# A change to a kernel

A Trainium2 kernel in Tile for eight cores. Each change is traced through the code before it is run; then its result is given, and at the end why.

## The inputs

From the reference program:

~~~python
D_MODEL = 1024
BATCH = 1
SEQ = 1024
DEPTH = 1
ATTN_HEADS = 8
HEAD_DIM = 64
KV_GROUPS = 2
HEADS_PER_GROUP = ATTN_HEADS // KV_GROUPS
ATTN_DIM = ATTN_HEADS * HEAD_DIM
KV_DIM = KV_GROUPS * HEAD_DIM
N_NSA_BRANCHES = 3
CMP_BLOCK = 32
CMP_STRIDE = 16
CMP_HIDDEN = 2 * HEAD_DIM
SLC_BLOCK = 64
N_SELECT = 16
WINDOW = 512
Q_BLOCK = 64
FORCE_BONUS = 1000.0
RWKV_HEADS = 8
RWKV_HEAD_DIM = 64
RWKV_DIM = RWKV_HEADS * RWKV_HEAD_DIM
W_LORA = 64
A_LORA = 64
G_LORA = 128
RWKV_MIX_DIM = 3 * RWKV_DIM + W_LORA + A_LORA + G_LORA
N_BRANCHES = 2
D_FF = 4 * D_MODEL
NSA_DIM = ATTN_DIM + 6 * KV_DIM + N_NSA_BRANCHES * ATTN_HEADS
PROJ_DIM = NSA_DIM + RWKV_MIX_DIM + N_BRANCHES * D_MODEL
RMS_EPS = 1e-6
GN_EPS = 64e-5
NEG_INF = -1e30
kernel_name = "nsa_rwkv7_gated_hybrid"
~~~

The reference program's inputs, by name, type and shape, before any split over the cores:

~~~text
x: bfloat16 [1, 1024, 1024]
mix_norm: bfloat16 [1, 1024]
w_in: bfloat16 [1, 1024, 5144]
q_gain: bfloat16 [1, 64]
k_gain: bfloat16 [1, 3, 64]
cmp_pos: bfloat16 [1, 2, 32, 64]
cmp_w1: bfloat16 [1, 2, 2048, 128]
cmp_w2: bfloat16 [1, 2, 128, 64]
w_attn_branch: bfloat16 [1, 512, 1024]
tok_mix: bfloat16 [1, 1792]
w0: bfloat16 [1, 512]
w_lora_up: bfloat16 [1, 64, 512]
a0: bfloat16 [1, 512]
a_lora_up: bfloat16 [1, 64, 512]
g_lora_up: bfloat16 [1, 128, 512]
k_k: bfloat16 [1, 512]
k_a: bfloat16 [1, 512]
r_k: bfloat16 [1, 8, 64]
ln_x_w: bfloat16 [1, 512]
ln_x_b: bfloat16 [1, 512]
w_rwkv_branch: bfloat16 [1, 512, 1024]
w_out: bfloat16 [1, 1024, 1024]
ffn_norm: bfloat16 [1, 1024]
w_ffn_up: bfloat16 [1, 1024, 4096]
w_ffn_down: bfloat16 [1, 4096, 1024]
~~~

## The kernel

This version passes the check below. Parts that the changes do not touch are left out, as marked.

~~~python
import contextlib
import math
import ml_dtypes
import numpy as np
import concourse.bass as bass
from concourse import mybir
ALL = ("core_a", "core_b", "hbm")
F32 = mybir.dt.float32
BF16 = mybir.dt.bfloat16
F16 = mybir.dt.float16
ACT = mybir.ActivationFunctionType
ALU = mybir.AluOpType
AX = mybir.AxisListType
GROUP = [list(range(8))]
NEG = -1.0e30
DECAY = math.exp(-0.5)
SMALL_M = -1.0e7
def input_shard_spec():
    return {
        "x": (None, ALL, None),
        "w_lora_up": (None, None, ALL),
        "a_lora_up": (None, None, ALL),
# ... lines 23 to 30 left out
    }
def _constants():
    i = np.arange(128)
    t, s = np.meshgrid(i, i)
# ... lines 35 to 72 left out
def kernel(tc, ins, outs):
    nc = tc.nc
    out = outs[0]
    PE, V, A, G, SY = nc.tensor, nc.vector, nc.scalar, nc.gpsimd, nc.sync
    def mm(o, l, r, start=True, stop=True):
        PE.matmul(o, lhsT=l, rhs=r, start=start, stop=stop, skip_group_check=True)
    pid = nc.partition_id()
# ... lines 80 to 82 left out
    with st:
        cp = st.enter_context(tc.tile_pool(name="cp", bufs=1))
        bg = st.enter_context(tc.tile_pool(name="bg", bufs=5))
        ps2 = st.enter_context(tc.tile_pool(name="ps2", bufs=2, space=bass.MemoryType.PSUM))
        ps1 = st.enter_context(tc.tile_pool(name="ps1", bufs=3, space=bass.MemoryType.PSUM))
        pso = st.enter_context(tc.tile_pool(name="pso", bufs=1, space=bass.MemoryType.PSUM))
        wks = contextlib.ExitStack()
        wk = wks.enter_context(tc.tile_pool(name="wk", bufs=1))
        lnexp = []
        def PO(shape, dt=F32):
            return pso.tile(shape, dt, tag="po", name="po")
        def act0(inst):
            for e in lnexp:
                tc.add_manual_dep(inst.ins, e.ins.name,
                                  mybir.DependencyInfo(mybir.DependencyClass.NoSync, mybir.DependencyReason.DATA),
                                  reason="one table load")
            return inst
        def P1(shape, dt=F32):
            return ps1.tile(shape, dt, tag="p1", name="p1")
        def P2(shape, dt=F32):
            return ps2.tile(shape, dt, tag="p2", name="p2")
        def T(name, shape, dt, pool=None):
            return (pool or cp).tile(shape, dt, name=name)
# ... lines 106 to 109 left out
        pL = phL.enter_context(tc.tile_pool(name="phL", bufs=1, side="right"))
        p1p = ph1.enter_context(tc.tile_pool(name="ph1", bufs=1))
        xo = T("xo", [128, 1024], BF16)
        SY.dma_start(out=xo[:], in_=ins["x"][0])
        mnb = T("mnb", [128, 8], BF16)
        A.dma_start(out=mnb[:], in_=ins["mix_norm"][0].rearrange("(k p) -> p k", p=128))
        cst = T("cst", [128, cdata.shape[1]], BF16)
        A.dma_start(out=cst[:, 0:256], in_=ctab[:, 0:256])
        lw = T("lw", [128, 64], BF16)
        A.dma_start(out=lw[0:64, :], in_=ins["w_lora_up"][0])
        A.dma_start(out=lw[64:128, :], in_=ins["a_lora_up"][0])
        lg = T("lg", [128, 64], BF16)
        A.dma_start(out=lg[:], in_=ins["g_lora_up"][0])
        def C(k):
            o, n = coff[k]
            return cst[:, o:o + n]
        mkt = T("mkt", [1, 8], F32)
        marks = []
        SYNC = mybir.DependencyInfo(mybir.DependencyClass.Sync, mybir.DependencyReason.DATA)
        def mark():
            trig = [i for i in nc.cur_bb.bb.instructions if "HostgenTrigger" in type(i).__name__ or "HostgenTrigger" in str(i)][-1]
            with tc.issue_after(trig):
                m = G.memset(mkt[:, len(marks):len(marks) + 1], 0.0)
            marks.append(m)
        def hold(dma):
            tc.add_manual_dep(dma.ins, marks[-1].ins.name, SYNC, reason="after the exchange")
        wv = w_in.rearrange("(kt p) c -> p kt c", p=128)
        wL = p1p.tile([128, 8, 256], BF16, name="wL", tag="wL")
# ... lines 138 to 141 left out
        SY.dma_start(out=wR[:, :, 192:256], in_=wv[:, :, bass.ds(pid * 64, 64)])
        def col(ap):
            return ap.rearrange("(p o) -> p o", o=1)
        lo64 = slice(0, 64)
        NV = 40
        vb = T("vb", [128, NV], BF16)
        vf = T("vf", [128, NV], F32)
# ... lines 149 to 160 left out
        epst = T("epst", [128, 4], F32)
        V.memset(epst[:, 0:1], 1e-6)
        V.memset(epst[:, 1:2], -0.5)
        V.memset(epst[:, 2:3], 8.0 * math.log(2.0))
        V.tensor_copy(out=mnf[:], in_=mnb[:])
        mu = ins["tok_mix"][0]
        lo64 = slice(0, 64)
        ld = G.dma_start
        ld(out=vb[lo64, 16:19], in_=mu[0:1536].rearrange("(j c) -> c j", c=512)[bass.ds(pid * 64, 64), :])
# ... lines 170 to 172 left out
        ld(out=vb[lo64, 28:29], in_=col(ins["r_k"][0].flatten()))
        def vec(j, r=slice(0, 128)):
            return vf[r, j:j + 1]
        def rsqrt(o, i):
            G.tensor_tensor(out=o, in0=i, in1=epst[0:i.shape[0], 1:2].to_broadcast(list(i.shape)), op=ALU.pow)
        identh = T("identh", [128, 128], F16)
        V.tensor_copy(out=identh[:], in_=C("ident"))
        onesh = T("onesh", [128, 128], F16)
        V.tensor_copy(out=onesh[:], in_=C("blockones"))
        ssq = T("ssq", [128, 2], F32)
        scr = p1p.tile([128, 1024], BF16, name="scr", tag="scr")
        A.activation(scr[:], xo[:], ACT.Square, accum_out=ssq[:, 0:1])
        V.tensor_scalar(out=ssq[:, 0:1], in0=ssq[:, 0:1], scalar1=1.0 / 1024, scalar2=1e-6, op0=ALU.mult, op1=ALU.add)
        rsqrt(ssq[:, 1:2], ssq[:, 0:1])
        dg = T("dg", [128, 128], F16, p1p)
        V.tensor_scalar(out=dg[:], in0=C("ident"), scalar1=ssq[:, 1:2], scalar2=None, op0=ALU.mult)
        uo = [T("uo%d" % h, [128, 4, 128], F16, p1p) for h in range(2)]
        wKV = T("wKV", [128, 8, 768], BF16, p1p)
        sqk_ = T("sqk_", [128, 256], F16, p1p)
        rsk = T("rsk", [128, 256], F32, p1p)
        gk = T("gk", [128, 2, 3, 128], F16, p1p)
        lo_ = T("lo_", [128, 2, 128], F16, p1p)
        kvR = T("kvR", [128, 8, 2, 3, 128], F16, pL)
        w1 = T("w1", [128, 32, 128], BF16, pL)
        wG = T("wG", [128, 8, 260], BF16, p1p)
        uT = [T("uT%d" % h, [128, 8, 4, 128], F16, p1p) for h in range(2)]
        for h in range(2):
# ... lines 200 to 202 left out
            V.tensor_tensor(out=uo[h][:], in0=pt[:], in1=mnf[:, 4 * h:4 * h + 4].unsqueeze(2).to_broadcast([128, 4, 128]), op=ALU.mult)
            with tc.collective(replica_groups=GROUP, shared_outs=[uT[h][:]], sems=1, stream="u%d" % h) as cc:
                (rv,) = cc.sems
                cc.remote_dma_broadcast_einops(uT[h][:], uo[h][:], remote_sem=rv, repeat="R p k t -> S p R k t")
                cc.wait_inc(rv, 16, acquire=[uT[h][:]])
        mark()
        V.tensor_copy(out=vb[64:128, 16:19], in_=vb[0:64, 16:19])
        V.tensor_copy(out=vb[64:128, 24:29], in_=vb[0:64, 24:29])
        V.tensor_copy(out=vb[64:128, 22:24], in_=vb[0:64, 22:24])
        V.tensor_copy(out=vf[:, 16:21], in_=vb[:, 16:21])
        V.tensor_copy(out=vf[:, 24:29], in_=vb[:, 24:29])
        V.tensor_copy(out=vf[:, 22:24], in_=vb[:, 22:24])
        V.tensor_copy(out=vf[:, 8:16], in_=vb[:, 8:16])
        V.tensor_scalar(out=vf[:, 29:34], in0=vb[:, 16:21], scalar1=-1.0, scalar2=1.0, op0=ALU.mult, op1=ALU.add)
        V.tensor_scalar(out=vf[:, 34:36], in0=vb[:, 24:26], scalar1=0.5, scalar2=None, op0=ALU.mult)
        V.tensor_scalar(out=vf[:, 36:37], in0=vb[:, 27:28], scalar1=0.5, scalar2=None, op0=ALU.mult)
        V.tensor_scalar(out=vf[:, 37:38], in0=vb[:, 27:28], scalar1=-0.5, scalar2=1.0, op0=ALU.mult, op1=ALU.add)
        V.tensor_scalar(out=vf[64:128, 38:39], in0=vb[64:128, 21:22], scalar1=0.125, scalar2=None, op0=ALU.mult)
# ... lines 221 to 226 left out
        lor = T("lor", [128, 2, 1026], F16, p1p)
        G.memset(lor[:, :, 0:2], 0.0)
        pl = P1([128, 2, 128])
        for j in range(2):
            for kt in range(8):
                mm(pl[:, j, :], wL[:, kt, 128 * j:128 * j + 128], uo[kt // 4][:, kt % 4, :], kt == 0, kt == 7)
        A.activation(lo_[:], pl[:], ACT.Copy)
        lview = lor[:, :, 2:1026].rearrange("p j (r t) -> p j r t", t=128)
        with tc.collective(replica_groups=GROUP, shared_outs=[lview], sems=1, stream="l") as cc:
            (rv,) = cc.sems
            cc.remote_dma_broadcast_einops(lview, lo_[:], remote_sem=rv, repeat="R p j t -> S p j R t")
            cc.wait_inc(rv, 16, acquire=[lview])
        def proj(c0):
            p = P2([128, 1024])
            for kh in range(2):
                for h in range(2):
                    for kt in range(4 * kh, 4 * kh + 4):
                        mm(p[:, 512 * h:512 * h + 512], wR[:, kt, c0:c0 + 128],
                           uT[kh][:, 4 * h:4 * h + 4, kt % 4, :], kt == 0, kt == 7)
            return p
# ... lines 247 to 250 left out
        for j, nm in ((1, "k"), (0, "r")):
            for h in range(2):
                A.activation(psh[nm][64 * h:64 * h + 64, 2:514], p[64 * j:64 * j + 64, 512 * h:512 * h + 512], ACT.Copy)
        q3 = [T("q%d" % b, [66, 1024], F16) for b in range(3)]
        p = proj(128)
        for h in range(2):
            A.activation(psh["v"][64 * h:64 * h + 64, 2:514], p[0:64, 512 * h:512 * h + 512], ACT.Copy)
        rq = slice(64, 128)
        sq = p1p.tile([128, 1024], F16, name="sqq", tag="scr")
        A.activation(sq[rq, :], p[rq, :], ACT.Square, scale=0.125)
        rs_t = p1p.tile([128, 1024], F32, name="rs_t", tag="wL")
# ... lines 262 to 266 left out
        V.scalar_tensor_tensor(out=q3[0][0:64, :], in0=p[rq, :], scalar=vec(38, rq),
                               in1=rs_t[rq, :], op0=ALU.mult, op1=ALU.mult)
# ... lines 269 to 276 left out
        for kt in range(8):
# ... lines 278 to 292 left out
        with tc.collective(replica_groups=GROUP, shared_outs=[kvR[:]], sems=1, stream="k") as cc:
            (rv,) = cc.sems
            cc.remote_dma_broadcast_einops(kvR[:], gk[:], remote_sem=rv, repeat="R p g a t -> S p R g a t")
            cc.wait_inc(rv, 16, acquire=[kvR[:]])
        mark()
        tail = False
        def wload(src, pool=None):
            t_ = (pool or bg).tile([128, 8, 1024], BF16, tag="big", name="big")
            d_ = SY.dma_start(out=t_[:], in_=src)
            if pool is None and not tail:
                hold(d_)
            return t_
        kt8 = lambda ap: ap.rearrange("(kt p) c -> p kt c", p=128)
        wab = bg.tile([128, 8, 1024], BF16, tag="big", name="big")
        hold(SY.dma_start(out=wab[:, 0:4, :], in_=kt8(ins["w_attn_branch"][0])))
        hold(SY.dma_start(out=wab[:, 4:8, :], in_=kt8(ins["w_rwkv_branch"][0])))
        wo = wload(kt8(ins["w_out"][0]))
        up_src = lambda j: kt8(ins["w_ffn_up"][0])[:, :, 1024 * j:1024 * j + 1024]
        dn_src = lambda j: kt8(ins["w_ffn_down"][0][1024 * j:1024 * j + 1024, :])
        wup = [wload(up_src(j)) for j in range(3)]
        ksT = T("ksT", [66, 1024], F16)
        kwT = T("kwT", [66, 1024], F16)
        kcT = T("kcT", [66, 64], F16)
# ... lines 316 to 318 left out
        for t_ in (ksT, kwT, kcT):
            G.memset(t_[64:66, :], 256.0)
        G.memset(kcT[0:64, :], 0.0)
        gv = nc.vector.partition_id() // 4
        own = lambda r, a_: kvR[r, :, bass.ds(gv, 1), a_, :].squeeze(2)
        t8 = lambda ap: ap.rearrange("p (r t) -> p r t", t=128)
        rkv_sel = []
        rkv_sel.append(lambda: V.tensor_copy(out=t8(kv[:]), in_=own(slice(0, 128), 1)))
# ... lines 327 to 329 left out
        mix = {}
# ... lines 331 to 343 left out
        V.tensor_scalar(out=rn[:], in0=pk[:], scalar1=1e-24, scalar2=None, op0=ALU.max)
# ... lines 345 to 347 left out
        for j in range(2):
# ... lines 349 to 351 left out
            lm.append(m)
        act0(A.activation(lm[0][0:64, :], lm[0][0:64, :], ACT.Tanh))
        act0(A.activation(lm[1][:], lm[1][:], ACT.Tanh, scale=0.5))
        V.tensor_scalar(out=lm[1][:], in0=lm[1][:], scalar1=0.5, scalar2=0.5, op0=ALU.mult, op1=ALU.add)
        sgs = T("sgs", [128, 8, 260], F16, p1p)
        gts = T("gts", [128, 8, 3], F32)
        for i in range(8):
            pt = P2([128, 260])
            for kt in range(8):
                mm(pt[:, 0:259], uT[kt // 4][:, i, kt % 4, :], wG[:, kt, 0:259], kt == 0, kt == 7)
            act0(A.activation(sgs[:, i, 0:259], pt[:, 0:259], ACT.Tanh, scale=0.5))
        V.tensor_scalar(out=sgs[:, :, 0:259], in0=sgs[:, :, 0:259], scalar1=0.5, scalar2=0.5, op0=ALU.mult, op1=ALU.add)
        V.tensor_copy(out=gts[:], in_=sgs[:, :, 256:259])
        sg = T("sg", [128, 8, 2, 128], F16)
        with tc.collective(replica_groups=GROUP, shared_outs=[sg[:]], sems=1, stream="g") as cc:
            (rv,) = cc.sems
            cc.remote_dma_broadcast_einops(sg[:], sgs[:, :, 0:256].rearrange("p i (b c) -> p i b c", b=2), remote_sem=rv,
                                           rearrange="R p S b c -> S p R b c")
            cc.wait_inc(rv, 16, acquire=[sg[:]])
        ph1.close()
        ph2 = contextlib.ExitStack()
        rk = ph2.enter_context(tc.tile_pool(name="rk", bufs=1, reuse_waits="tile"))
        pha = contextlib.ExitStack()
        ident = C("ident")
        def R(name, shape, dt):
            return rk.tile(shape, dt, name=name)
        rec = [T("rec%d" % b, [128, 8, 64], BF16) for b in range(2)]
        def a2a(dst, src, stream):
            with tc.collective(replica_groups=GROUP, shared_outs=[dst[:]], sems=1, stream=stream) as cc:
                (rv,) = cc.sems
                inc = cc.remote_dma_broadcast_einops(dst[:], src[:], remote_sem=rv, rearrange="R p S f -> S p R f")
                cc.wait_inc(rv, 16, acquire=[dst[:]])
        sgf = lambda b, ns: sg[:, ns.start // 128:ns.stop // 128, b, :]
        def branch(b, dst, pool):
            pt = pool([128, 4, 128], BF16)
            rv = rec[b][:].rearrange("p a b -> p (a b)")
            for k in range(4):
                PE.transpose(pt[:, k, :], rv[:, 128 * k:128 * k + 128], ident)
            yT = T("yT%d" % b, [128, 4, 128], BF16)
            V.tensor_copy(out=yT[:], in_=pt[:])
            for n in range(2):
                ns = slice(512 * n, 512 * n + 512)
                p = pool([128, 512])
                for k in range(4):
                    mm(p[:], yT[:, k, :], wab[:, 4 * b + k, ns], k == 0, k == 3)
                V.tensor_tensor(out=dst[:, ns].rearrange("p (r c) -> p r c", c=128),
                                in0=p[:].rearrange("p (r c) -> p r c", c=128), in1=sgf(b, ns), op=ALU.mult)
        gT = R("gT", [128, 8, 64], F32)
        pg = P1([128, 8, 64])
        for i in range(8):
            mm(pg[:, i, :], lm[1][:, i * 128:(i + 1) * 128], lg[:])
        A.activation(gT[:], pg[:], ACT.Copy)
        za, aa = R("zw", [128, 512], F32), R("za", [128, 512], F32)
        for j, dst in enumerate((za, aa)):
            pz = P1([128, 512])
            r = slice(64 * j, 64 * j + 64)
            for h in range(2):
                mm(pz[64 * h:64 * h + 64, :], lw[r, :], lm[0][r, 512 * h:512 * h + 512])
            A.activation(dst[:], pz[:], ACT.Tanh, scale=0.5, bias=vec(34 + j))
        ldc = za
        V.tensor_scalar(out=ldc[:], in0=za[:], scalar1=-0.5 * DECAY, scalar2=-0.5 * DECAY, op0=ALU.mult, op1=ALU.add)
        cm = R("cm", [128, 4, 128], F32)
        G.memset(cm[:], 1.0)
        G.memset(cm[:, :, 0:1], 0.0)
        L = rk.tile([128, 4, 128], F32, name="L", tag="t2")
        f2 = lambda t: t[:].rearrange("p a b -> p (a b)")
        V.tensor_tensor_scan(out=f2(L), data0=f2(cm), data1=ldc[:], initial=0.0, op0=ALU.mult, op1=ALU.add)
        lmid = R("lmid", [128, 4, 1], F32)
        V.tensor_copy(out=lmid[:], in_=L[:, :, 63:64])
        V.tensor_tensor(out=L[:], in0=L[:], in1=lmid[:].to_broadcast([128, 4, 128]), op=ALU.subtract)
        Lp = R("Lp", [128, 512], F32)
        V.tensor_tensor(out=Lp[:], in0=f2(L), in1=ldc[:], op=ALU.subtract)
        Ep, En, Em = rk.tile([128, 512], F32, name="Ep", tag="t0"), rk.tile([128, 512], F32, name="En", tag="t1"), Lp
        A.activation(Ep[:], f2(L), ACT.Exp)
        A.activation(En[:], f2(L), ACT.Exp, scale=-1.0)
        A.activation(Em[:], Lp[:], ACT.Exp)
        fc = R("fc", [128, 4], F32)
        lm2 = R("lm2", [128, 4], F32)
        G.memset(lm2[:], 0.0)
        V.tensor_copy(out=lm2[:, 0:3], in_=lmid[:, 1:4, 0])
        V.tensor_copy(out=lm2[0:64, 3:4], in_=lmid[64:128, 0, :])
        V.tensor_tensor(out=fc[:], in0=lm2[:], in1=L[:, :, 127], op=ALU.add)
        anc_a = A.activation(fc[:], fc[:], ACT.Exp)
        kk = rn
        V.scalar_tensor_tensor(out=kk[:], in0=mix["k"][:], scalar=vec(26), in1=rn[:], op0=ALU.mult, op1=ALU.mult)
        AR = R("AR", [128, 4, 2, 128], BF16)
        v3 = lambda t: t[:].rearrange("p (a b) -> p a b", a=4)
        V.scalar_tensor_tensor(out=AR[:, :, 0, :], in0=v3(kk), scalar=-1.0, in1=v3(Em), op0=ALU.mult, op1=ALU.mult)
        V.tensor_tensor(out=AR[:, :, 1, :], in0=v3(mix["r"]), in1=v3(Ep), op=ALU.mult)
        km = R("km", [128, 512], F32)
        V.tensor_scalar(out=km[:], in0=aa[:], scalar1=vec(36), scalar2=vec(37), op0=ALU.mult, op1=ALU.add)
        V.tensor_tensor(out=km[:], in0=km[:], in1=mix["k"][:], op=ALU.mult)
        sa = aa
        V.tensor_scalar(out=sa[:], in0=aa[:], scalar1=0.5, scalar2=0.5, op0=ALU.mult, op1=ALU.add)
        V.tensor_tensor(out=sa[:], in0=sa[:], in1=kk[:], op=ALU.mult)
        Bt = R("Bt", [128, 4, 128], BF16)
        V.tensor_tensor(out=f2(Bt), in0=sa[:], in1=En[:], op=ALU.mult)
        Kt = R("Kt", [128, 4, 128], BF16)
        V.tensor_tensor(out=f2(Kt), in0=km[:], in1=En[:], op=ALU.mult)
        rkb = R("rkb", [128, 4, 128], BF16)
        anc_v = V.scalar_tensor_tensor(out=f2(rkb), in0=km[:], scalar=vec(28), in1=mix["r"][:], op0=ALU.mult, op1=ALU.mult)
        vb16 = R("vb16", [128, 512], BF16)
        G.tensor_copy(out=vb16[:], in_=mix["v"][:])
        TM = {}
        for nm, src in (("K", lambda j: Kt[:, j, :]), ("B", lambda j: Bt[:, j, :]),
# ... lines 457 to 468 left out
        AAV = TM["AAV"]
# ... lines 470 to 473 left out
        V.tensor_copy(out=bon[:].rearrange("p h j -> p j h"), in_=pb[:].rearrange("p (j h) -> p j h", h=2))
        amask = C("amask").rearrange("p (a b) -> p a b", a=2)
        AM = R("AM", [128, 8, 4, 128], BF16)
# ... lines 477 to 487 left out
        X = rk.tile([128, 8, 128], F16, name="X")
        XT = rk.tile([128, 8, 128], F16, name="XT")
# ... lines 490 to 498 left out
        for l in range(1, 7):
            b = 1 << l
            Y1 = rk.tile([128, 8, 128], F16, name="Y1", tag="Y1", bufs=2)
# ... lines 502 to 528 left out
        V.tensor_copy(out=AAV[:, :, 1, :], in_=p[:])
        GH = R("GH", [128, 8, 2, 64], BF16)
# ... lines 531 to 543 left out
        PT = R("PT", [128, 4, 64], BF16)
        V.tensor_tensor(out=PT[:], in0=pP[:], in1=C("eye64").unsqueeze(1).to_broadcast([128, 4, 64]), op=ALU.add)
        fQ = R("fQ", [128, 4, 64], F32)
        V.tensor_tensor(out=fQ[:], in0=pQ[:], in1=fc[:].unsqueeze(2).to_broadcast([128, 4, 64]), op=ALU.mult)
        RG = R("RG", [128, 4, 128], BF16)
        V.tensor_tensor(out=RG[:], in0=pR[:], in1=AR[:, :, 1, :], op=ALU.add)
        Z = R("Z", [128, 4, 64], BF16)
# ... lines 551 to 566 left out
        G.tensor_tensor(out=wg[:], in0=gT[:], in1=row8(1), op=ALU.mult)
        bv = rk.tile([128, 8, 64], F32, name="bv", tag="t2")
        G.tensor_tensor(out=bv[:], in0=TM["V"][:], in1=bc(bon[:].rearrange("p h j -> p (h j)")), op=ALU.mult)
        G.tensor_tensor(out=bv[:], in0=bv[:], in1=row8(2), op=ALU.add)
        G.tensor_tensor(out=bv[:], in0=bv[:], in1=gT[:], op=ALU.mult)
        mean = R("mean", [128, 8], F32)
        yc = rk.tile([128, 8, 64], F32, name="yc", tag="t0")
# ... lines 574 to 586 left out
        ysq = rk.tile([128, 8, 64], F32, name="ysq", tag="t1")
        A.activation(ysq[:], yc[:], ACT.Square)
        var = R("var", [128, 8], F32)
        V.tensor_reduce(out=var[:], in_=ysq[:], axis=AX.X, op=ALU.add)
        V.tensor_scalar(out=var[:], in0=var[:], scalar1=1.0 / 64, scalar2=64e-5, op0=ALU.mult, op1=ALU.add)
        rsqrt(var[:], var[:])
        V.tensor_tensor(out=yc[:], in0=yc[:], in1=wg[:], op=ALU.mult)
        V.tensor_tensor(out=yc[:], in0=yc[:], in1=bc(var[:]), op=ALU.mult)
        ybb = R("ybb", [128, 8, 64], BF16)
        V.tensor_tensor(out=ybb[:], in0=yc[:], in1=bv[:], op=ALU.add)
# ... lines 597 to 647 left out
        at = pha.enter_context(tc.tile_pool(name="at", bufs=1, side="right", reuse_waits="tile"))
        mx = T("mx", [128, 3, 8], F32)
        q0 = q3[0]
        for i in range(8):
            qi = q0[0:64, i * 128:(i + 1) * 128]
            w = (i + 1) * 128
            p = P2([128, 1024])
            for n in range(0, w, 512):
                e = min(n + 512, w)
                mm(p[:, n:e], qi, ksT[0:64, n:e])
            mm(p[:, i * 128:w], ident, C("diag_qk"), False, True)
            V.tensor_reduce(out=mx[:, 1, i:i + 1], in_=p[:, 0:w], axis=AX.X, op=ALU.max)
            lo = max(0, i - 4)
            n0 = (i + 1 - lo)
            p = P2([128, 1024])
            for a0 in range(0, n0, 4):
                a1 = min(a0 + 4, n0)
                mm(p[:, a0 * 128:a1 * 128], qi, kwT[0:64, (lo + a0) * 128:(lo + a1) * 128])
            mm(p[:, (n0 - 1) * 128:n0 * 128], ident, C("diag_qk"), False, True)
            if i >= 4:
                mm(p[:, 0:128], ident, C("edge_qk"), False, True)
            V.tensor_reduce(out=mx[:, 2, i:i + 1], in_=p[:, 0:n0 * 128], axis=AX.X, op=ALU.max)
        p = PO([128, 8, 64])
        mm(p[:].rearrange("p a b -> p (a b)"), ident, C("cmp_qk"), True, False)
        for i in range(8):
            mm(p[:, i, :], q0[0:64, i * 128:(i + 1) * 128], kcT[0:64, :], False, i == 7)
        V.tensor_reduce(out=mx[:, 0, :], in_=p[:], axis=AX.X, op=ALU.max)
        V.tensor_scalar(out=mx[:], in0=mx[:], scalar1=SMALL_M, scalar2=-1.0 / 256, op0=ALU.max, op1=ALU.mult)
        m2 = T("m2", [128, 3, 8, 2], F16, at)
        V.tensor_copy(out=m2[:, :, :, 0], in_=mx[:])
        V.tensor_tensor(out=m2[:, :, :, 1], in0=mx[:], in1=m2[:, :, :, 0], op=ALU.subtract)
        for b in range(3):
            p = P2([128, 1024])
            for i in range(8):
                mm(p[64:66, i * 128:(i + 1) * 128], m2[:, b, i, :], identh[:])
            if b == 1:
                V.tensor_copy(out=q3[b][64:66, :], in_=p[64:66, :])
            else:
                A.activation(q3[b][64:66, :], p[64:66, :], ACT.Copy)
        ya = T("ya", [128, 8, 64], F32, at)
        yab = T("yab", [128, 8, 64], BF16)
        scl = T("scl", [128, 8], F32)
        for b in (0, 1, 2):
            pts = []
            if b == 0:
                p = P2([128, 1024])
                for n in range(2):
                    mm(p[0:64, 512 * n:512 * n + 512], kcT[:], q3[0][:, 512 * n:512 * n + 512])
                for i in range(8):
                    mm(p[0:64, 128 * i:128 * i + 128], C("cmp_qk")[:, 64 * i:64 * i + 64], ident, False, True)
                pt = at.tile([128, 1024], F16, name="ptc")
                A.activation(pt[0:63, :], p[0:63, :], ACT.Exp)
                pts.append((pt, 0))
            else:
                kT = ksT if b == 1 else kwT
                for j in range(8):
# ... lines 704 to 712 left out
                    pt = at.tile([128, (8 - j) * 128], F16, name="pt%d" % j, tag="pt%d" % j)
                    A.activation(pt[:, 0:w], p[:, 0:w], ACT.Exp)
                    pts.append((pt, j))
            for g in range(2):
# ... lines 717 to 727 left out
                sc = at.tile([128, 4, 1], F32, name="sc", tag="sc", bufs=4)
                V.tensor_scalar(out=sc[:], in0=po[:, :, 64:65], scalar1=1e-30, scalar2=None, op0=ALU.max)
                V.reciprocal(out=sc[:], in_=sc[:])
                V.tensor_tensor(out=sc[:], in0=sc[:], in1=gts[:, gs, b:b + 1], op=ALU.mult)
                scb = sc[:].to_broadcast([128, 4, 64])
                if b == 0:
                    V.tensor_tensor(out=ya[:, gs, :], in0=po[:, :, 0:64], in1=scb, op=ALU.mult)
                else:
                    tmp = at.tile([128, 4, 64], F32, name="tmp", tag="tmp", bufs=2)
                    V.tensor_tensor(out=tmp[:], in0=po[:, :, 0:64], in1=scb, op=ALU.mult)
                    dst = yab if b == 2 else ya
                    G.tensor_tensor(out=dst[:, gs, :], in0=ya[:, gs, :], in1=tmp[:], op=ALU.add)
        a2a(rec[0], yab, "a")
        mga = T("mga", [128, 1024], F16)
        branch(0, mga, PO)
# ... lines 743 to 745 left out
        dn = st.enter_context(tc.tile_pool(name="dn", bufs=2, reuse_waits="tile"))
        tl = st.enter_context(tc.tile_pool(name="tl", bufs=1, reuse_waits="tile"))
# ... lines 748 to 751 left out
        def TL(name, shape, dt):
            return tl.tile(shape, dt, name=name)
        mgb = TL("mgb", [128, 1024], F32)
        branch(1, mgb, P1)
        mb = TL("mb", [128, 1024], BF16)
        for n in range(2):
            ns = slice(512 * n, 512 * n + 512)
            V.tensor_tensor(out=mb[:, ns], in0=mga[:, ns], in1=mgb[:, ns], op=ALU.add)
        mT = TL("mT", [128, 8, 128], BF16)
        for g in range(2):
            pt = P1([128, 4, 128], BF16)
            for k in range(4):
                PE.transpose(pt[:, k, :], mb[:, 512 * g + 128 * k:512 * g + 128 * k + 128], ident)
            A.activation(mT[:, 4 * g:4 * g + 4], pt[:], ACT.Copy)
        x1 = TL("x1", [128, 1024], F32)
        p = P2([128, 1024])
        hs = TL("hs", [128, 4], F32)
        for n in range(2):
            ns = slice(512 * n, 512 * n + 512)
            for k in range(8):
                mm(p[:, ns], mT[:, k, :], wo[:, k, ns], k == 0, k == 7)
            V.tensor_tensor(out=x1[:, ns], in0=p[:, ns], in1=xo[:, ns], op=ALU.add)
            A.activation(mgb[:, ns], x1[:, ns], ACT.Square, accum_out=hs[:, n:n + 1])
        V.tensor_tensor(out=hs[:, 2:3], in0=hs[:, 0:1], in1=hs[:, 1:2], op=ALU.add)
        V.tensor_scalar(out=hs[:, 2:3], in0=hs[:, 2:3], scalar1=1.0 / 1024, scalar2=1e-6, op0=ALU.mult, op1=ALU.add)
        rsqrt(hs[:, 3:4], hs[:, 2:3])
        hb_ = TL("hb_", [128, 1024], BF16)
        hT = TL("hT", [128, 8, 128], BF16)
        for g in range(2):
            ns = slice(512 * g, 512 * g + 512)
            V.tensor_scalar(out=hb_[:, ns], in0=x1[:, ns], scalar1=hs[:, 3:4], scalar2=None, op0=ALU.mult)
            pt = P1([128, 4, 128], BF16)
            for k in range(4):
                PE.transpose(pt[:, k, :], hb_[:, 512 * g + 128 * k:512 * g + 128 * k + 128], ident)
            V.tensor_tensor(out=hT[:, 4 * g:4 * g + 4], in0=pt[:],
                            in1=vf[:, 8 + 4 * g:12 + 4 * g].unsqueeze(2).to_broadcast([128, 4, 128]), op=ALU.mult)
        act = TL("act", [128, 32, 128], BF16)
        for f4 in range(8):
            p = P1([128, 4, 128])
            for f in range(4):
                ff = 4 * f4 + f
# ... lines 793 to 796 left out
            rl = tl.tile([128, 4, 128], F32, name="rl", tag="rl", bufs=2)
            A.activation(rl[:], p[:], ACT.Relu)
            V.tensor_tensor(out=act[:, 4 * f4:4 * f4 + 4], in0=rl[:], in1=rl[:], op=ALU.mult)
        for n in range(4):
            ns = slice(256 * n, 256 * n + 256)
            ev = TL("ev%d" % n, [128, 8, 256], BF16)
            fo = TL("fo%d" % n, [128, 256], BF16)
            p = P1([128, 256])
            for k in range(32):
                mm(p[:], act[:, k, :], wdn[k // 8][:, k % 8, ns], k == 0, k == 31)
            V.tensor_tensor(out=fo[:], in0=p[:], in1=x1[:, ns], op=ALU.add)
            with tc.collective(replica_groups=GROUP, shared_outs=[ev[:]], sems=1, stream="f%d" % n) as cc:
                (rv,) = cc.sems
                cc.remote_dma_broadcast_einops(ev[:], fo[:], remote_sem=rv, repeat="R p f -> S p R f")
                cc.wait_inc(rv, 16, acquire=[ev[:]])
            SY.dma_start(out=out[0].rearrange("(r p) c -> p r c", p=128)[:, :, ns], in_=ev[:])
~~~

## The check

Each version is built for the chip and then run in the instruction-level simulator with its race detector on. The run must end, and the outputs must be finite and agree with the reference within bounds. A version can fail by a data race, a semaphore race, a deadlock, NaN or inf, wrong values, a read of memory that it has not written, or a refusal by the build. The simulator fills memory that was never written with NaN and refuses most reads of bytes that still belong to an earlier tile. Tile gives a tile its slot at its first write; tiles of one tag take their slots in the order in which the code first writes them, while other ready work may be reordered; a deadlock over slots is found when the kernel is built. The race detector takes semaphore waits and drains, with what follows from them, as order. Queue order serves between TensorE's matmuls and transposes, except in the row-tile case below; on another engine it does not order a compute instruction's write after an earlier compute instruction's read, whatever the distance. It also counts as data races, when nothing orders them, two engines on one PSUM bank and 32-partition quadrant, reads included; two matmuls from different row tiles of one tiling mode into one bank and quadrant; and two Pool instructions in which different Q7 cores both read or both write the same 16 partitions, the cores being counted from each operand's start partition. A wait on an engine's compute instruction covers its earlier compute instructions. Most reads of SBUF or PSUM bytes last written under another tensor's name are refused, padding included.

## Change 1, to the kernel above

~~~diff
--- before.py
+++ after.py
@@ -163,6 +163,16 @@
         V.memset(epst[:, 1:2], -0.5)
         V.memset(epst[:, 2:3], 8.0 * math.log(2.0))
         V.tensor_copy(out=mnf[:], in_=mnb[:])
+        q3 = [T("q%d" % b, [128, 1024], F16) for b in range(3)]
+        ksT = T("ksT", [128, 1024], F16)
+        kwT = T("kwT", [128, 1024], F16)
+        kcT = T("kcT", [128, 64], F16)
+        hi64 = slice(64, 128)
+        for t_ in (ksT, kwT, *q3):
+            V.memset(t_[hi64, :], 0.0)
+        V.memset(kcT[:], 0.0)
+        for t_ in (ksT, kwT, kcT):
+            V.memset(t_[64:66, :], 256.0)
         mu = ins["tok_mix"][0]
         lo64 = slice(0, 64)
         ld = G.dma_start
@@ -182,8 +192,8 @@
         ssq = T("ssq", [128, 2], F32)
         scr = p1p.tile([128, 1024], BF16, name="scr", tag="scr")
         A.activation(scr[:], xo[:], ACT.Square, accum_out=ssq[:, 0:1])
-        V.tensor_scalar(out=ssq[:, 0:1], in0=ssq[:, 0:1], scalar1=1.0 / 1024, scalar2=1e-6, op0=ALU.mult, op1=ALU.add)
-        rsqrt(ssq[:, 1:2], ssq[:, 0:1])
+        A.activation(ssq[:, 1:2], ssq[:, 0:1], ACT.Ln, scale=1.0 / 1024, bias=epst[:, 0:1])
+        A.activation(ssq[:, 1:2], ssq[:, 1:2], ACT.Exp, scale=-0.5)
         dg = T("dg", [128, 128], F16, p1p)
         V.tensor_scalar(out=dg[:], in0=C("ident"), scalar1=ssq[:, 1:2], scalar2=None, op0=ALU.mult)
         uo = [T("uo%d" % h, [128, 4, 128], F16, p1p) for h in range(2)]
@@ -205,6 +215,18 @@
                 (rv,) = cc.sems
                 cc.remote_dma_broadcast_einops(uT[h][:], uo[h][:], remote_sem=rv, repeat="R p k t -> S p R k t")
                 cc.wait_inc(rv, 16, acquire=[uT[h][:]])
+        lor = T("lor", [128, 2, 1026], F16, p1p)
+        G.memset(lor[:, :, 0:2], 0.0)
+        pl = P1([128, 2, 128])
+        for j in range(2):
+            for kt in range(8):
+                mm(pl[:, j, :], wL[:, kt, 128 * j:128 * j + 128], uo[kt // 4][:, kt % 4, :], kt == 0, kt == 7)
+        A.activation(lo_[:], pl[:], ACT.Copy)
+        lview = lor[:, :, 2:1026].rearrange("p j (r t) -> p j r t", t=128)
+        with tc.collective(replica_groups=GROUP, shared_outs=[lview], sems=1, stream="l") as cc:
+            (rv,) = cc.sems
+            cc.remote_dma_broadcast_einops(lview, lo_[:], remote_sem=rv, repeat="R p j t -> S p j R t")
+            cc.wait_inc(rv, 16, acquire=[lview])
         mark()
         V.tensor_copy(out=vb[64:128, 16:19], in_=vb[0:64, 16:19])
         V.tensor_copy(out=vb[64:128, 24:29], in_=vb[0:64, 24:29])
@@ -224,18 +246,9 @@
         hold(SY.dma_start(out=cst[:, 256:], in_=ctab[:, 256:]))
         for c in range(2):
             hold(SY.dma_start(out=w1[64 * c:64 * c + 64], in_=ins["cmp_w1"][0, c].rearrange("(j d) h -> d j h", d=64)))
-        lor = T("lor", [128, 2, 1026], F16, p1p)
-        G.memset(lor[:, :, 0:2], 0.0)
-        pl = P1([128, 2, 128])
-        for j in range(2):
-            for kt in range(8):
-                mm(pl[:, j, :], wL[:, kt, 128 * j:128 * j + 128], uo[kt // 4][:, kt % 4, :], kt == 0, kt == 7)
-        A.activation(lo_[:], pl[:], ACT.Copy)
-        lview = lor[:, :, 2:1026].rearrange("p j (r t) -> p j r t", t=128)
-        with tc.collective(replica_groups=GROUP, shared_outs=[lview], sems=1, stream="l") as cc:
-            (rv,) = cc.sems
-            cc.remote_dma_broadcast_einops(lview, lo_[:], remote_sem=rv, repeat="R p j t -> S p j R t")
-            cc.wait_inc(rv, 16, acquire=[lview])
+        pw = P1([128, 512])
+        for _ in range(13):
+            mm(pw[:], onesh[:], uo[1][:])
         def proj(c0):
             p = P2([128, 1024])
             for kh in range(2):
@@ -251,7 +264,6 @@
         for j, nm in ((1, "k"), (0, "r")):
             for h in range(2):
                 A.activation(psh[nm][64 * h:64 * h + 64, 2:514], p[64 * j:64 * j + 64, 512 * h:512 * h + 512], ACT.Copy)
-        q3 = [T("q%d" % b, [66, 1024], F16) for b in range(3)]
         p = proj(128)
         for h in range(2):
             A.activation(psh["v"][64 * h:64 * h + 64, 2:514], p[0:64, 512 * h:512 * h + 512], ACT.Copy)
@@ -310,15 +322,9 @@
         up_src = lambda j: kt8(ins["w_ffn_up"][0])[:, :, 1024 * j:1024 * j + 1024]
         dn_src = lambda j: kt8(ins["w_ffn_down"][0][1024 * j:1024 * j + 1024, :])
         wup = [wload(up_src(j)) for j in range(3)]
-        ksT = T("ksT", [66, 1024], F16)
-        kwT = T("kwT", [66, 1024], F16)
-        kcT = T("kcT", [66, 64], F16)
         vt = T("vt", [128, 8, 2, 65], F16)
         kv = T("kv", [128, 1024], F16, wk)
         G.memset(vt[:, :, :, 64:65], 1.0)
-        for t_ in (ksT, kwT, kcT):
-            G.memset(t_[64:66, :], 256.0)
-        G.memset(kcT[0:64, :], 0.0)
         gv = nc.vector.partition_id() // 4
         own = lambda r, a_: kvR[r, :, bass.ds(gv, 1), a_, :].squeeze(2)
         t8 = lambda ap: ap.rearrange("p (r t) -> p r t", t=128)
@@ -353,20 +359,25 @@
         act0(A.activation(lm[0][0:64, :], lm[0][0:64, :], ACT.Tanh))
         act0(A.activation(lm[1][:], lm[1][:], ACT.Tanh, scale=0.5))
         V.tensor_scalar(out=lm[1][:], in0=lm[1][:], scalar1=0.5, scalar2=0.5, op0=ALU.mult, op1=ALU.add)
-        sgs = T("sgs", [128, 8, 260], F16, p1p)
         gts = T("gts", [128, 8, 3], F32)
+        sgs = T("sgs", [128, 8, 2, 128], F16, p1p)
+        for b in range(2):
+            p = P2([128, 1024])
+            for h in range(2):
+                for kt in range(8):
+                    mm(p[:, 512 * h:512 * h + 512], wG[:, kt, 128 * b:128 * b + 128], uT[kt // 4][:, 4 * h:4 * h + 4, kt % 4, :], kt == 0, kt == 7)
+            act0(A.activation(sgs[:, :, b, :], p[:].rearrange("p (i t) -> p i t", t=128), ACT.Tanh, scale=0.5))
+        pt = PO([128, 8, 3])
         for i in range(8):
-            pt = P2([128, 260])
             for kt in range(8):
-                mm(pt[:, 0:259], uT[kt // 4][:, i, kt % 4, :], wG[:, kt, 0:259], kt == 0, kt == 7)
-            act0(A.activation(sgs[:, i, 0:259], pt[:, 0:259], ACT.Tanh, scale=0.5))
-        V.tensor_scalar(out=sgs[:, :, 0:259], in0=sgs[:, :, 0:259], scalar1=0.5, scalar2=0.5, op0=ALU.mult, op1=ALU.add)
-        V.tensor_copy(out=gts[:], in_=sgs[:, :, 256:259])
+                mm(pt[:, i, :], uT[kt // 4][:, i, kt % 4, :], wG[:, kt, 256:259], kt == 0, kt == 7)
+        act0(A.activation(gts[:], pt[:], ACT.Tanh, scale=0.5))
+        V.tensor_scalar(out=gts[:], in0=gts[:], scalar1=0.5, scalar2=0.5, op0=ALU.mult, op1=ALU.add)
+        V.tensor_scalar(out=sgs[:], in0=sgs[:], scalar1=0.5, scalar2=0.5, op0=ALU.mult, op1=ALU.add)
         sg = T("sg", [128, 8, 2, 128], F16)
         with tc.collective(replica_groups=GROUP, shared_outs=[sg[:]], sems=1, stream="g") as cc:
             (rv,) = cc.sems
-            cc.remote_dma_broadcast_einops(sg[:], sgs[:, :, 0:256].rearrange("p i (b c) -> p i b c", b=2), remote_sem=rv,
-                                           rearrange="R p S b c -> S p R b c")
+            cc.remote_dma_broadcast_einops(sg[:], sgs[:], remote_sem=rv, rearrange="R p S b t -> S p R b t")
             cc.wait_inc(rv, 16, acquire=[sg[:]])
         ph1.close()
         ph2 = contextlib.ExitStack()
@@ -381,8 +392,7 @@
                 (rv,) = cc.sems
                 inc = cc.remote_dma_broadcast_einops(dst[:], src[:], remote_sem=rv, rearrange="R p S f -> S p R f")
                 cc.wait_inc(rv, 16, acquire=[dst[:]])
-        sgf = lambda b, ns: sg[:, ns.start // 128:ns.stop // 128, b, :]
-        def branch(b, dst, pool):
+        def branch(b, pool):
             pt = pool([128, 4, 128], BF16)
             rv = rec[b][:].rearrange("p a b -> p (a b)")
             for k in range(4):
@@ -390,12 +400,16 @@
             yT = T("yT%d" % b, [128, 4, 128], BF16)
             V.tensor_copy(out=yT[:], in_=pt[:])
             for n in range(2):
-                ns = slice(512 * n, 512 * n + 512)
-                p = pool([128, 512])
-                for k in range(4):
-                    mm(p[:], yT[:, k, :], wab[:, 4 * b + k, ns], k == 0, k == 3)
-                V.tensor_tensor(out=dst[:, ns].rearrange("p (r c) -> p r c", c=128),
-                                in0=p[:].rearrange("p (r c) -> p r c", c=128), in1=sgf(b, ns), op=ALU.mult)
+                p = pool([128, 4, 128])
+                for m in range(4):
+                    for k in range(4):
+                        mm(p[:, m, :], wab[:, 4 * b + k, 512 * n + 128 * m:512 * n + 128 * m + 128], yT[:, k, :], k == 0, k == 3)
+                ms = slice(4 * n, 4 * n + 4)
+                if b == 0:
+                    V.tensor_tensor(out=mga[:, ms, :], in0=p[:], in1=sg[:, ms, 0, :], op=ALU.mult)
+                else:
+                    V.tensor_tensor(out=mgb[:, ms, :], in0=p[:], in1=sg[:, ms, 1, :], op=ALU.mult)
+                    V.tensor_tensor(out=mT[:, ms, :], in0=mgb[:, ms, :], in1=mga[:, ms, :], op=ALU.add)
         gT = R("gT", [128, 8, 64], F32)
         pg = P1([128, 8, 64])
         for i in range(8):
@@ -408,48 +422,48 @@
             for h in range(2):
                 mm(pz[64 * h:64 * h + 64, :], lw[r, :], lm[0][r, 512 * h:512 * h + 512])
             A.activation(dst[:], pz[:], ACT.Tanh, scale=0.5, bias=vec(34 + j))
-        ldc = za
-        V.tensor_scalar(out=ldc[:], in0=za[:], scalar1=-0.5 * DECAY, scalar2=-0.5 * DECAY, op0=ALU.mult, op1=ALU.add)
-        cm = R("cm", [128, 4, 128], F32)
+        ldc = rk.tile([128, 4, 129], F32, name="ldc", tag="t1")
+        G.memset(ldc[:, :, 0:1], 0.0)
+        v3 = lambda t: t[:].rearrange("p (a b) -> p a b", a=4)
+        f2 = lambda t: t[:].rearrange("p a b -> p (a b)")
+        V.tensor_scalar(out=ldc[:, :, 1:129], in0=v3(za), scalar1=-0.5 * DECAY, scalar2=-0.5 * DECAY, op0=ALU.mult, op1=ALU.add)
+        cm = R("cm", [128, 4, 129], F32)
         G.memset(cm[:], 1.0)
         G.memset(cm[:, :, 0:1], 0.0)
-        L = rk.tile([128, 4, 128], F32, name="L", tag="t2")
-        f2 = lambda t: t[:].rearrange("p a b -> p (a b)")
-        V.tensor_tensor_scan(out=f2(L), data0=f2(cm), data1=ldc[:], initial=0.0, op0=ALU.mult, op1=ALU.add)
+        L = rk.tile([128, 4, 129], F32, name="L", tag="t2")
+        V.tensor_tensor_scan(out=f2(L), data0=f2(cm), data1=f2(ldc), initial=0.0, op0=ALU.mult, op1=ALU.add)
         lmid = R("lmid", [128, 4, 1], F32)
-        V.tensor_copy(out=lmid[:], in_=L[:, :, 63:64])
-        V.tensor_tensor(out=L[:], in0=L[:], in1=lmid[:].to_broadcast([128, 4, 128]), op=ALU.subtract)
-        Lp = R("Lp", [128, 512], F32)
-        V.tensor_tensor(out=Lp[:], in0=f2(L), in1=ldc[:], op=ALU.subtract)
-        Ep, En, Em = rk.tile([128, 512], F32, name="Ep", tag="t0"), rk.tile([128, 512], F32, name="En", tag="t1"), Lp
-        A.activation(Ep[:], f2(L), ACT.Exp)
-        A.activation(En[:], f2(L), ACT.Exp, scale=-1.0)
-        A.activation(Em[:], Lp[:], ACT.Exp)
+        V.tensor_copy(out=lmid[:], in_=L[:, :, 64:65])
+        V.tensor_tensor(out=L[:], in0=L[:], in1=lmid[:].to_broadcast([128, 4, 129]), op=ALU.subtract)
+        Ep, En = rk.tile([128, 4, 129], F32, name="Ep", tag="t0"), rk.tile([128, 4, 128], F32, name="En", tag="t1")
+        A.activation(Ep[:], L[:], ACT.Exp)
+        A.activation(En[:], L[:, :, 1:129], ACT.Exp, scale=-1.0)
         fc = R("fc", [128, 4], F32)
         lm2 = R("lm2", [128, 4], F32)
         G.memset(lm2[:], 0.0)
         V.tensor_copy(out=lm2[:, 0:3], in_=lmid[:, 1:4, 0])
         V.tensor_copy(out=lm2[0:64, 3:4], in_=lmid[64:128, 0, :])
-        V.tensor_tensor(out=fc[:], in0=lm2[:], in1=L[:, :, 127], op=ALU.add)
+        V.tensor_tensor(out=fc[:], in0=lm2[:], in1=L[:, :, 128], op=ALU.add)
         anc_a = A.activation(fc[:], fc[:], ACT.Exp)
         kk = rn
         V.scalar_tensor_tensor(out=kk[:], in0=mix["k"][:], scalar=vec(26), in1=rn[:], op0=ALU.mult, op1=ALU.mult)
+        km = R("km", [128, 512], F32)
+        sa = R("sa", [128, 512], F32)
+        A.activation(sa[:], aa[:], ACT.Copy, scale=0.5, bias=0.5)
+        A.activation(km[:], aa[:], ACT.Identity, scale=vec(36), bias=vec(37))
         AR = R("AR", [128, 4, 2, 128], BF16)
-        v3 = lambda t: t[:].rearrange("p (a b) -> p a b", a=4)
-        V.scalar_tensor_tensor(out=AR[:, :, 0, :], in0=v3(kk), scalar=-1.0, in1=v3(Em), op0=ALU.mult, op1=ALU.mult)
-        V.tensor_tensor(out=AR[:, :, 1, :], in0=v3(mix["r"]), in1=v3(Ep), op=ALU.mult)
-        km = R("km", [128, 512], F32)
-        V.tensor_scalar(out=km[:], in0=aa[:], scalar1=vec(36), scalar2=vec(37), op0=ALU.mult, op1=ALU.add)
-        V.tensor_tensor(out=km[:], in0=km[:], in1=mix["k"][:], op=ALU.mult)
-        sa = aa
-        V.tensor_scalar(out=sa[:], in0=aa[:], scalar1=0.5, scalar2=0.5, op0=ALU.mult, op1=ALU.add)
         V.tensor_tensor(out=sa[:], in0=sa[:], in1=kk[:], op=ALU.mult)
+        G.tensor_tensor(out=km[:], in0=km[:], in1=mix["k"][:], op=ALU.mult)
+        V.scalar_tensor_tensor(out=AR[:, :, 0, :], in0=v3(kk), scalar=-1.0, in1=Ep[:, :, 0:128], op0=ALU.mult, op1=ALU.mult)
         Bt = R("Bt", [128, 4, 128], BF16)
-        V.tensor_tensor(out=f2(Bt), in0=sa[:], in1=En[:], op=ALU.mult)
+        V.tensor_tensor(out=Bt[:], in0=v3(sa), in1=En[:], op=ALU.mult)
+        V.tensor_tensor(out=AR[:, :, 1, :], in0=v3(mix["r"]), in1=Ep[:, :, 1:129], op=ALU.mult)
         Kt = R("Kt", [128, 4, 128], BF16)
-        V.tensor_tensor(out=f2(Kt), in0=km[:], in1=En[:], op=ALU.mult)
+        anc_v = V.tensor_tensor(out=Kt[:], in0=v3(km), in1=En[:], op=ALU.mult)
+        rr = R("rr", [128, 512], F32)
         rkb = R("rkb", [128, 4, 128], BF16)
-        anc_v = V.scalar_tensor_tensor(out=f2(rkb), in0=km[:], scalar=vec(28), in1=mix["r"][:], op0=ALU.mult, op1=ALU.mult)
+        G.tensor_scalar(out=rr[:], in0=mix["r"][:], scalar1=vec(28), scalar2=None, op0=ALU.mult)
+        G.tensor_tensor(out=f2(rkb), in0=km[:], in1=rr[:], op=ALU.mult)
         vb16 = R("vb16", [128, 512], BF16)
         G.tensor_copy(out=vb16[:], in_=mix["v"][:])
         TM = {}
@@ -647,47 +661,49 @@
         phL.close()
         at = pha.enter_context(tc.tile_pool(name="at", bufs=1, side="right", reuse_waits="tile"))
         mx = T("mx", [128, 3, 8], F32)
+        m2 = T("m2", [128, 3, 8, 2], F16, at)
         q0 = q3[0]
+        def finish_max(b):
+            V.tensor_scalar(out=mx[:, b, :], in0=mx[:, b, :], scalar1=SMALL_M, scalar2=-1.0 / 256, op0=ALU.max, op1=ALU.mult)
+            V.tensor_copy(out=m2[:, b, :, 0], in_=mx[:, b, :])
+            V.tensor_tensor(out=m2[:, b, :, 1], in0=mx[:, b, :], in1=m2[:, b, :, 0], op=ALU.subtract)
+            p = P2([128, 1024])
+            for i in range(8):
+                mm(p[64:66, i * 128:(i + 1) * 128], m2[:, b, i, :], identh[:])
+            A.activation(q3[b][64:66, :], p[64:66, :], ACT.Copy)
         for i in range(8):
-            qi = q0[0:64, i * 128:(i + 1) * 128]
+            qi = q0[:, i * 128:(i + 1) * 128]
             w = (i + 1) * 128
             p = P2([128, 1024])
             for n in range(0, w, 512):
                 e = min(n + 512, w)
-                mm(p[:, n:e], qi, ksT[0:64, n:e])
+                mm(p[:, n:e], qi, ksT[:, n:e])
             mm(p[:, i * 128:w], ident, C("diag_qk"), False, True)
             V.tensor_reduce(out=mx[:, 1, i:i + 1], in_=p[:, 0:w], axis=AX.X, op=ALU.max)
+        finish_max(1)
+        for i in range(8):
+            qi = q0[:, i * 128:(i + 1) * 128]
             lo = max(0, i - 4)
             n0 = (i + 1 - lo)
             p = P2([128, 1024])
             for a0 in range(0, n0, 4):
                 a1 = min(a0 + 4, n0)
-                mm(p[:, a0 * 128:a1 * 128], qi, kwT[0:64, (lo + a0) * 128:(lo + a1) * 128])
+                mm(p[:, a0 * 128:a1 * 128], qi, kwT[:, (lo + a0) * 128:(lo + a1) * 128])
             mm(p[:, (n0 - 1) * 128:n0 * 128], ident, C("diag_qk"), False, True)
             if i >= 4:
                 mm(p[:, 0:128], ident, C("edge_qk"), False, True)
             V.tensor_reduce(out=mx[:, 2, i:i + 1], in_=p[:, 0:n0 * 128], axis=AX.X, op=ALU.max)
+        finish_max(2)
         p = PO([128, 8, 64])
         mm(p[:].rearrange("p a b -> p (a b)"), ident, C("cmp_qk"), True, False)
         for i in range(8):
-            mm(p[:, i, :], q0[0:64, i * 128:(i + 1) * 128], kcT[0:64, :], False, i == 7)
+            mm(p[:, i, :], q0[:, i * 128:(i + 1) * 128], kcT[:], False, i == 7)
         V.tensor_reduce(out=mx[:, 0, :], in_=p[:], axis=AX.X, op=ALU.max)
-        V.tensor_scalar(out=mx[:], in0=mx[:], scalar1=SMALL_M, scalar2=-1.0 / 256, op0=ALU.max, op1=ALU.mult)
-        m2 = T("m2", [128, 3, 8, 2], F16, at)
-        V.tensor_copy(out=m2[:, :, :, 0], in_=mx[:])
-        V.tensor_tensor(out=m2[:, :, :, 1], in0=mx[:], in1=m2[:, :, :, 0], op=ALU.subtract)
-        for b in range(3):
-            p = P2([128, 1024])
-            for i in range(8):
-                mm(p[64:66, i * 128:(i + 1) * 128], m2[:, b, i, :], identh[:])
-            if b == 1:
-                V.tensor_copy(out=q3[b][64:66, :], in_=p[64:66, :])
-            else:
-                A.activation(q3[b][64:66, :], p[64:66, :], ACT.Copy)
+        finish_max(0)
         ya = T("ya", [128, 8, 64], F32, at)
         yab = T("yab", [128, 8, 64], BF16)
         scl = T("scl", [128, 8], F32)
-        for b in (0, 1, 2):
+        for b in (1, 2, 0):
             pts = []
             if b == 0:
                 p = P2([128, 1024])
@@ -730,16 +746,16 @@
                 V.reciprocal(out=sc[:], in_=sc[:])
                 V.tensor_tensor(out=sc[:], in0=sc[:], in1=gts[:, gs, b:b + 1], op=ALU.mult)
                 scb = sc[:].to_broadcast([128, 4, 64])
-                if b == 0:
+                if b == 1:
                     V.tensor_tensor(out=ya[:, gs, :], in0=po[:, :, 0:64], in1=scb, op=ALU.mult)
                 else:
                     tmp = at.tile([128, 4, 64], F32, name="tmp", tag="tmp", bufs=2)
                     V.tensor_tensor(out=tmp[:], in0=po[:, :, 0:64], in1=scb, op=ALU.mult)
-                    dst = yab if b == 2 else ya
+                    dst = yab if b == 0 else ya
                     G.tensor_tensor(out=dst[:, gs, :], in0=ya[:, gs, :], in1=tmp[:], op=ALU.add)
         a2a(rec[0], yab, "a")
-        mga = T("mga", [128, 1024], F16)
-        branch(0, mga, PO)
+        mga = T("mga", [128, 8, 128], F32)
+        branch(0, PO)
         pha.close()
         ph2.close()
         wks.close()
@@ -751,40 +767,32 @@
         wdn += [wload(dn_src(j)) for j in range(1, 4)]
         def TL(name, shape, dt):
             return tl.tile(shape, dt, name=name)
-        mgb = TL("mgb", [128, 1024], F32)
-        branch(1, mgb, P1)
-        mb = TL("mb", [128, 1024], BF16)
-        for n in range(2):
-            ns = slice(512 * n, 512 * n + 512)
-            V.tensor_tensor(out=mb[:, ns], in0=mga[:, ns], in1=mgb[:, ns], op=ALU.add)
+        mgb = TL("mgb", [128, 8, 128], F32)
         mT = TL("mT", [128, 8, 128], BF16)
-        for g in range(2):
-            pt = P1([128, 4, 128], BF16)
-            for k in range(4):
-                PE.transpose(pt[:, k, :], mb[:, 512 * g + 128 * k:512 * g + 128 * k + 128], ident)
-            A.activation(mT[:, 4 * g:4 * g + 4], pt[:], ACT.Copy)
+        branch(1, P1)
         x1 = TL("x1", [128, 1024], F32)
+        x1b = TL("x1b", [128, 1024], BF16)
+        hT = TL("hT", [128, 8, 128], BF16)
         p = P2([128, 1024])
         hs = TL("hs", [128, 4], F32)
+        junk2 = TL("junk2", [128, 512], BF16)
         for n in range(2):
             ns = slice(512 * n, 512 * n + 512)
             for k in range(8):
                 mm(p[:, ns], mT[:, k, :], wo[:, k, ns], k == 0, k == 7)
+            V.tensor_tensor(out=x1b[:, ns], in0=p[:, ns], in1=xo[:, ns], op=ALU.add)
+            pt = P1([128, 4, 128], BF16)
+            for k in range(4):
+                PE.transpose(pt[:, k, :], x1b[:, 512 * n + 128 * k:512 * n + 128 * k + 128], ident)
+            V.tensor_tensor(out=hT[:, 4 * n:4 * n + 4], in0=pt[:],
+                            in1=vf[:, 8 + 4 * n:12 + 4 * n].unsqueeze(2).to_broadcast([128, 4, 128]), op=ALU.mult)
+        for n in range(2):
+            ns = slice(512 * n, 512 * n + 512)
             V.tensor_tensor(out=x1[:, ns], in0=p[:, ns], in1=xo[:, ns], op=ALU.add)
-            A.activation(mgb[:, ns], x1[:, ns], ACT.Square, accum_out=hs[:, n:n + 1])
+            A.activation(junk2[:], x1[:, ns], ACT.Square, accum_out=hs[:, n:n + 1])
         V.tensor_tensor(out=hs[:, 2:3], in0=hs[:, 0:1], in1=hs[:, 1:2], op=ALU.add)
         V.tensor_scalar(out=hs[:, 2:3], in0=hs[:, 2:3], scalar1=1.0 / 1024, scalar2=1e-6, op0=ALU.mult, op1=ALU.add)
-        rsqrt(hs[:, 3:4], hs[:, 2:3])
-        hb_ = TL("hb_", [128, 1024], BF16)
-        hT = TL("hT", [128, 8, 128], BF16)
-        for g in range(2):
-            ns = slice(512 * g, 512 * g + 512)
-            V.tensor_scalar(out=hb_[:, ns], in0=x1[:, ns], scalar1=hs[:, 3:4], scalar2=None, op0=ALU.mult)
-            pt = P1([128, 4, 128], BF16)
-            for k in range(4):
-                PE.transpose(pt[:, k, :], hb_[:, 512 * g + 128 * k:512 * g + 128 * k + 128], ident)
-            V.tensor_tensor(out=hT[:, 4 * g:4 * g + 4], in0=pt[:],
-                            in1=vf[:, 8 + 4 * g:12 + 4 * g].unsqueeze(2).to_broadcast([128, 4, 128]), op=ALU.mult)
+        V.reciprocal(out=hs[:, 3:4], in_=hs[:, 2:3])
         act = TL("act", [128, 32, 128], BF16)
         for f4 in range(8):
             p = P1([128, 4, 128])
@@ -804,7 +812,7 @@
             p = P1([128, 256])
             for k in range(32):
                 mm(p[:], act[:, k, :], wdn[k // 8][:, k % 8, ns], k == 0, k == 31)
-            V.tensor_tensor(out=fo[:], in0=p[:], in1=x1[:, ns], op=ALU.add)
+            V.scalar_tensor_tensor(out=fo[:], in0=p[:], scalar=hs[:, 3:4], in1=x1[:, ns], op0=ALU.mult, op1=ALU.add)
             with tc.collective(replica_groups=GROUP, shared_outs=[ev[:]], sems=1, stream="f%d" % n) as cc:
                 (rv,) = cc.sems
                 cc.remote_dma_broadcast_einops(ev[:], fo[:], remote_sem=rv, repeat="R p f -> S p R f")
~~~

### Trace

1. The hunks, in order.
(a) `q3`, `ksT`, `kwT` and `kcT` move up and grow from 66 to 128 partitions, with V memsets.
(b) The first rsqrt becomes Ln then Exp on A.
(c) The "l" exchange moves ahead of the first `mark()`.
(d) Thirteen matmuls go into an unused `pw` (tag p1).
(e) The old allocations and G memsets go.
(f) The gates are computed channel-major: `sgs` [128,8,2,128], and a PO tile for `gts`.
(g) `branch` yields channel-major products into `mga`, `mgb`, `mT`.
(h) The decay scan is padded to 129 columns in tags t0, t1, t2; `Lp`/`Em` go; `sa` and `rr` are new.
(i) Maxima are split by `finish_max`, and the matmuls take 128 rows.
(j) The attention order becomes 1, 2, 0.
(k) The tail defers the norm: `x1b`, `junk2`, and a reciprocal.

2. (a) Are all 128 rows written before they are read? `V.memset(t_[hi64, :], 0.0)` covers rows 64 to 127 of `ksT`, `kwT` and the three `q3` tiles. `V.memset(kcT[:], 0.0)` covers all of `kcT`. Rows 64:66 of the key tiles then take 256. `q3[0][0:64, :]` is written by the printed `scalar_tensor_tensor`. The lower rows of `ksT`, `kwT`, `q3[1]` and `q3[2]` are filled in left-out lines that the diff does not alter, and the old kernel used those rows too. The two memsets on V overlap on rows 64:66, a write after a write that Tile's tile history tracks. Bytes per partition do not change, since a tile of 66 partitions already reserves its bytes on all 128.

3. (b) `ssq[:, 0:1]` is the sum of squares. Ln gives ln(sum/1024 + 1e-6), with its bias from `epst[:, 0:1]`, set by `V.memset(epst[:, 0:1], 1e-6)`. Exp with scale -0.5 gives the inverse root. The bias is a per-partition SBUF operand, which the Trainium skill's ScalarE page allows. Both inputs are positive, so there is no NaN. The following V op takes column 1 as a scalar; Tile supplies that wait.

4. (c) Could the earlier "l" exchange wait on a held DMA? It needs `lo_`, from `pl`, from `wL` and `uo`. `hold` reads `marks[-1]`, so nothing before the first `mark()` can be held, and `wL` is created before it. The mark's memset is issued after the last trigger, now that of "l". The chain is "l", memset, held loads, with no edge back. `lview` reaches columns 2:1026 and the G memset covers 0:2, so `lor` is whole. No cycle forms.

5. (d) `pw` is one bank: 512 fp32. `onesh` is [128,128] F16, and `uo[1][:]` has 4 x 128 = 512 columns. Every matmul has start and stop set, and nobody reads `pw`. PSUM holds 2 x 2 + 3 + 1 = 8 banks, as before. `uo[1]` is also the source of a remote send, but this is only another read.

6. (f) For b=0, h=0, `wG[:, kt, 0:128]` against `uT` gives channels by tokens 0 to 511; h=1 takes the second bank. So `sgs[:, i, b, t]` is channel, token block, branch, token. `R p S b t -> S p R b t` gives core S an `sg[c, R, b, t]`: channel block R over its own tokens. The `gts` tile has eight groups of three columns in one bank. Does a later start spoil an earlier group? Starting clears bits and not data, and each group ends before the next begins; only Tanh reads afterwards. 0.5 tanh(x/2) + 0.5 is applied to both.

7. (g) `p[:, m, :]` has `wab` columns 512n+128m as stationary operand and `yT[:, k, :]` as moving one: 128 channels by 128 tokens, block 4n+m. For n=0, m=0 it is block 0; for n=1, m=3 it is block 7. `sg[:, ms, b, :]` has that layout. `mT[:, k, :]` has channels on partitions, which is what `wo[:, k, ns]` contracts, so the removed transposes are not missed. `branch(0)` never evaluates `mgb` or `mT`; both exist before `branch(1, P1)`. Each V op has one PSUM input.

8. (h) With `cm` and `ldc` zero in column 0 of each 129, the scan gives 0, then the running sum in columns 1 to 128. Old index 63 is new 64 and old 127 is new 128; both are changed. Old `Em` at t was exp of the sum before t: `Ep[:, :, 0:128]`. `En` takes 1:129. In flat order, column 129 has `cm` 0, so the second block restarts. `G.memset(ldc[:, :, 0:1], 0.0)` and the V write to 1:129 fill the tile.

9. Tag t1 has one slot: `ldc`, then `En`, then `ysq`. Does `En` wait on something that needs `En`? The last reader of `ldc` is the scan, which precedes `L` and `Ep`. The slot is freed without `En`. Tag t0 is `Ep` then `yc`; t2 is `L` then `bv`. The readers of `L` are the two Exps and `fc`. No circle closes. Left-out lines may use these tags too, but lie after these readers.

10. `sa` = 0.5 aa + 0.5 by Copy and `km` by Identity with [128,1] scale and bias: the affine step ScalarE carries. The G ops on `km`, `rr` and `rkb` are all in SBUF and start at partition 0, `vec(28)` included, so core k serves the same 16 partitions in each. No cross-core read arises. `anc_v` moves to the `Kt` op; its users, left out, come after it in either version.

11. (i) Do rows 64:66 disturb the maxima? `ksT[64:66]` is 256 but `q0[64:66]` is 0 until `finish_max(0)`, which follows all three uses of `q0`. Rows 66 to 127 are zero on both sides. `finish_max(1)` and `finish_max(2)` write other tiles. The A write into `q3[0][64:66]` waits for the PE reads through Tile. All contractions now have 128 rows, so no 64-row tile meets a 128-row one here.

12. (j) b=1 writes `ya`, b=2 adds in place, and b=0 writes `yab`. The conditions moved with the order. Tags pt0 to pt7 go 1 then 2 as before; `ptc` stands alone. Lines inside these loops are left out and not guessed.

13. (k) With r the inverse root, relu(rz) squared is r squared times relu(z) squared, and `hs[:, 3:4]` is 1/(mean + eps) = r squared. `fo` = p * r squared + x1 matches. `x1b` is fully written per half before its transposes, `x1` before `fo`. `junk2` is rewritten by A and never read. `p` is read twice by V with no write between.

14. Space: `mga` grows by 2 KiB, `rk` by about 2 KiB, and the tail shrinks by 1 KiB. The pool totals cannot be formed from the printed lines. This stays the main open risk.

15. No fault follows from the traced lines. The riskiest new access is the 128-row read of `q3`, `ksT` and `kwT`, closed by `V.memset(t_[hi64, :], 0.0)`; next is slot t1, closed by the scan being the last reader of `ldc`. A pass is expected, with space or a left-out line as the residual doubt.

Verdict before the run: it passes the check (chance of passing: 80 in 100).

### Result

The version passed the check.

## Why change 1 passed

A near version read memory that it had not written, or went out of bounds:

~~~text
concourse.bass_interp.WorkerFailure: Worker process crashed during simulation: 1 (exit code 1), 2 (exit code 1), 3 (exit code 1), 4 (exit code 1), 5 (exit code 1), 6 (exit code 1), 7 (exit code 1), 8 (exit code 1)
Worker 1 raised RuntimeError: Attempt to read data for sbuf tensor q0_164 (id: 21) accessed memory that's partially uninitialized
(The other workers' errors are in this exception's `raised`, and on stderr.)
~~~

From that version to this one:

~~~diff
--- before.py
+++ after.py
@@ -249,5 +249,5 @@
         pw = P1([128, 512])
         for _ in range(13):
-            mm(pw[:], onesh[:], q3[0][:, 0:512])
+            mm(pw[:], onesh[:], uo[1][:])
         def proj(c0):
             p = P2([128, 1024])
~~~

The riskiest place is the filler loop `for _ in range(13): mm(pw[:], onesh[:], uo[1][:])`. Its result is never read, but its operands are, and a matmul with 128 rows reads 128 partitions of the moving operand. `uo[1]` is [128, 4, 128] and fully written by `V.tensor_tensor(out=uo[h][:], ...)` before the loop: 512 columns, one bank of `pw`.

The near version fed `q3[0][:, 0:512]` instead. At that point of the code only rows 64 to 127 of `q3[0]` had been written, by `V.memset(t_[hi64, :], 0.0)`. Rows 0 to 63 get their first printed write later, by `V.scalar_tensor_tensor(out=q3[0][0:64, :], ...)`, after `proj(128)`. The message fits: `sbuf tensor q0_164`, `partially uninitialized`. It names the tensor, not the instruction, so the filler matmul as reader follows from the one differing line, since the version without that read passed.

The same memset also protects the widened reads `q0[:, i * 128:(i + 1) * 128]` and `ksT[:, n:e]`, and `V.memset(kcT[:], 0.0)` protects `kcT[:]`: rows 66 to 127 are zero on both sides. The deciding rule, that a matmul's operands must be written before it reads them, comes from the check and the message.

On a chip. No chip run of this version is shown, and a pass in the simulator leaves that open.

The trace in hindsight. The forecast was right. Step 5 holds the deciding operand, `uo[1][:]` with 4 x 128 = 512 columns, but did not say that `uo[1]` is fully written first; the printed `V.tensor_tensor(out=uo[h][:], ...)` does that. Step 2 gave the writers of `q3[0]` correctly.
Step 14 holds on a recount of "the tail shrinks by 1 KiB". Removed per partition: `mb` 2048 and `hb_` 2048 bytes; added: `x1b` 2048 and `junk2` 1024. With `mgb`, `mT` and `hT` unchanged the net is indeed 4096 - 3072 = 1024, so that count stands; "`rk` by about 2 KiB" does too: `sa` and `rr` add 4096, `Lp` leaves with 2048. Three sentences elsewhere are false, without harm to the forecast. Step 3's "Both inputs are positive" fails for Exp: its input is a logarithm, negative where the mean square plus 1e-6 is below 1, and Exp of any finite input still gives no NaN. Step 7's "Each V op has one PSUM input" holds for the products with `sg`, but the add into `mT` has none. Step 9's list of the readers of `L` leaves out the copy into `lmid` and the in-place subtract, which both come before the Exps.
Steps 2, 9, 10 and 12 rested partly on left-out lines; the pass settles them and the space doubt for the simulator.

To carry over. When filler matmuls are added whose result nobody reads, check that every partition and column of their operands was written earlier in the code, and not only the part that a memset covers.
